# A change to a kernel

A Trainium2 kernel in Tile for eight cores. Each change is traced through the code before it is run; then its result is given, and at the end why.

## The inputs

From the reference program:

~~~python
D_MODEL = 1024
BATCH = 1
SEQ = 512
DEPTH = 1
D_MIX = D_MODEL
D_POOL = D_MIX // 2
D_CONV = D_MIX - D_POOL
POOL_WINDOWS = (2, 4, 8, 16)
N_POOL_GROUPS = len(POOL_WINDOWS)
POOL_GROUP_DIM = D_POOL // N_POOL_GROUPS
N_CONV_HEADS = 8
CONV_WIDTH = 3
D_IN_PROJ = D_POOL + 3 * D_CONV
N_EXPERTS = 32
TOP_K = 4
D_FF = D_MODEL
SWIGLU_LIMIT = 7.0
SWIGLU_ALPHA = 1.702
EXPERT_BLOCK = 128
PLE_DIM = 256
DEEPNORM_ALPHA = (2.0 * DEPTH) ** 0.25
DEEPNORM_BETA = (8.0 * DEPTH) ** -0.25
LN_EPS = 1e-5
kernel_name = "hybrid_pool_shortconv_moe_deepnorm"
_first_inputs = setup_float32
_narrow_inputs = setup_float32
~~~

The reference program's inputs, by name, type and shape, before any split over the cores:

~~~text
x: bfloat16 [1, 512, 1024]
p: bfloat16 [1, 1, 512, 256]
w_in: bfloat16 [1, 1024, 2048]
pool_mix: bfloat16 [1, 4, 128, 128]
pool_scale: bfloat16 [1, 512]
conv_w: bfloat16 [1, 3, 512]
w_out: bfloat16 [1, 1024, 1024]
ln1_g: bfloat16 [1, 1024]
ln1_b: bfloat16 [1, 1024]
router_w: bfloat16 [1, 1024, 32]
router_b: bfloat16 [1, 32]
w_gate_up: bfloat16 [1, 32, 1024, 2048]
b_gate_up: bfloat16 [1, 32, 2048]
w_down: bfloat16 [1, 32, 1024, 1024]
b_down: bfloat16 [1, 32, 1024]
ln2_g: bfloat16 [1, 1024]
ln2_b: bfloat16 [1, 1024]
ple_proj: bfloat16 [1, 256, 1024]
ple_gate_w: bfloat16 [1, 1024, 1024]
ple_gate_b: bfloat16 [1, 1024]
ln3_g: bfloat16 [1, 1024]
ln3_b: bfloat16 [1, 1024]
~~~

## The kernel

This version passes the check below.

~~~python
import numpy as np
import ml_dtypes
import concourse.bass as bass
import concourse.tile as tile
from concourse import mybir
BF = mybir.dt.bfloat16
F32 = mybir.dt.float32
ALU = mybir.AluOpType
ACTF = mybir.ActivationFunctionType
PSUM = bass.MemoryType.PSUM
SYNC = mybir.DependencyInfo(mybir.DependencyClass.Sync, mybir.DependencyReason.DATA)
AX = ("core_a", "core_b", "hbm")
ALPHA = 2.0 ** 0.25
S = 96
NE = 4
EPS = 1e-5
DEPTH = 5
def input_shard_spec():
    return {
        "w_gate_up": (None, AX, None, None),
        "b_gate_up": (None, AX, None),
        "w_down": (None, AX, None, None),
        "b_down": (None, AX, None),
    }
def _tables():
    bf = ml_dtypes.bfloat16
    ident = np.eye(128)
    t = np.arange(128)
    upper = (t[:, None] < t[None, :]).astype(np.float64)
    ones = np.ones((128, 128))
    sel = np.zeros((128, 4, 64))
    for p in range(128):
        for n in range(4):
            sel[p, n, n * 16 + p % 16] = 1.0
    avg = np.zeros((128, 128))
    for p in range(128):
        avg[p, p % 64] = 1.0 / 1024
        avg[p, p % 64 + 64] = 1.0 / 1024
    iota = np.broadcast_to(np.arange(S), (128, S))
    base = np.concatenate([ident, upper, ones, sel.reshape(128, 256), avg, iota], axis=1)
    pms = np.zeros((8, 128, 384))
    for r in range(8):
        w = (2, 4, 8, 16)[r // 2]
        pm = np.zeros((128, 3, 128))
        for tt in range(128):
            cnt = min(tt + 1, w)
            for k in range(w):
                if tt - k >= 0:
                    pm[tt - k, 0, tt] += 1.0 / cnt
                    pm[tt - k, 1, tt] += 1.0 / w
                else:
                    pm[tt - k + 128, 2, tt] += 1.0 / w
            pm[tt, 0, tt] -= 1.0
            pm[tt, 1, tt] -= 1.0
        pms[r] = pm.reshape(128, 384)
    return base.astype(bf), pms.astype(bf)
def kernel(tc, ins, outs):
    nc = tc.nc
    out = outs[0]
    cb_np, pm_np = _tables()
    cb_d = nc.inline_tensor(cb_np, name="cst_bf")
    pm_d = nc.inline_tensor(pm_np, name="cst_pool")
    x = ins["x"][0]
    w_in = ins["w_in"][0]
    w_out = ins["w_out"][0]
    wgu = ins["w_gate_up"][0]
    wdn = ins["w_down"][0]
    G8 = [list(range(8))]
    from contextlib import ExitStack
    with ExitStack() as st:
        wp = st.enter_context(tc.tile_pool(name="wring", bufs=12))
        cp = st.enter_context(tc.tile_pool(name="const", bufs=1))
        pp = st.enter_context(tc.tile_pool(name="psum", bufs=2, space=PSUM))
        recv1 = cp.tile([128, 4, 1024], BF, name="recv1")
        x1 = cp.tile([128, 2, 4, 512], BF, name="x1")
        gall = cp.tile([128, 4, 32], F32, name="gall")
        recv2 = cp.tile([128, 4, 1024], BF, name="recv2")
        every = cp.tile([128, 4, 1024], BF, name="every")
        cc = st.enter_context(tc.collective(
            replica_groups=G8, shared_outs=[recv1[:], x1[:], gall[:], recv2[:], every[:]], sems=8))
        sem = cc.sems
        pid = nc.partition_id()
        g = pid // 2
        chain = []
        def wdma(o, i):
            d = nc.sync.dma_start(out=o, in_=i)
            if len(chain) >= DEPTH:
                tc.add_manual_dep(d.ins, chain[-DEPTH].ins.name, SYNC, reason="throttle")
            chain.append(d)
            for _ in range(2 if len(chain) % 2 else 0):
                if pend:
                    nc.sync.dma_start(out=pend[0][0], in_=pend[0][1])
                    pend.pop(0)
            return d
        def after(i, *pre):
            for p_ in pre:
                tc.add_manual_dep(i.ins, p_.ins.name, SYNC, reason="order")
            return i
        stA = ExitStack()
        ap_ = stA.enter_context(tc.tile_pool(name="phaseA", bufs=1))
        xb = ap_.tile([128, 4, 1024], BF, name="xb")
        x_v = x.rearrange("(n p) d -> p n d", p=128)
        NCB = 768 + S
        cb = cp.tile([128, NCB], BF, name="cb")
        w_in_v = w_in.rearrange("(k p) (s c) -> p k s c", p=128, s=4)
        wi = {}
        for s_ in range(4):
            wi[s_] = ap_.tile([128, 8, 64], BF, name=f"wi{s_}")
        def wi_load(eng, s_):
            eng.dma_start(out=wi[s_][:], in_=w_in_v[:, :, s_, bass.ds(pid * 64, 64)])
        nc.scalar.dma_start(out=cb[:], in_=cb_d[:, :])
        nc.sync.dma_start(out=xb[:, 0:2], in_=x_v[:, 0:2])
        nc.sync.dma_start(out=xb[:, 2:4], in_=x_v[:, 2:4])
        wi_load(nc.scalar, 0)
        wi_load(nc.sync, 2)
        pm = ap_.tile([128, 3, 128], BF, name="pm")
        nc.scalar.dma_start(out=pm[:], in_=pm_d[bass.ds(pid, 1), :, :].squeeze(0).rearrange("p (i t) -> p i t", i=3))
        wi_load(nc.sync, 3)
        wi_load(nc.sync, 1)
        ident = cb[:, 0:128]
        upper = cb[:, 128:256]
        ones = cb[:, 256:384]
        vec1 = ap_.tile([4, 128], BF, name="vec1")
        cwv = ins["conv_w"][0][:, bass.ds(pid * 64, 64)]
        nc.gpsimd.dma_start(out=vec1[0:3, 0:64], in_=cwv)
        nc.gpsimd.dma_start(out=vec1[0:3, 64:128], in_=cwv)
        nc.gpsimd.dma_start(out=vec1[3:4, :], in_=ins["pool_scale"][:, bass.ds(g * 128, 128)])
        pmix = ap_.tile([64, 128], BF, name="pmix")
        nc.gpsimd.dma_start(out=pmix[:], in_=ins["pool_mix"][0].rearrange("g c d -> (g c) d")[bass.ds(pid * 64, 64), :])
        wo_p = ap_.tile([128, 1024], BF, name="wo_p")
        nc.sync.dma_start(out=wo_p[:], in_=w_out[bass.ds(g * 128, 128), :])
        wo_c = ap_.tile([128, 1024], BF, name="wo_c")
        for hh in range(2):
            nc.sync.dma_start(out=wo_c[64 * hh:64 * hh + 64, :], in_=w_out[bass.ds(pid * 64 + 512, 64), :])
        pend = []
        rw = ap_.tile([128, 8, 32], BF, name="rw")
        pend.append((rw[:], ins["router_w"][0].rearrange("(k p) e -> p k e", p=128)))
        vec = ap_.tile([80, 128], BF, name="vec")
        pend.append((vec[64:72, :], ins["ln1_g"][0].rearrange("(k c) -> k c", c=128)))
        pend.append((vec[72:80, :], ins["ln1_b"][0].rearrange("(k c) -> k c", c=128)))
        pend.append((vec[0:64, :], ins["b_gate_up"][0].rearrange("e (f c) -> (e f) c", c=128)))
        rb = ap_.tile([1, 32], BF, name="rb")
        pend.append((rb[:], ins["router_b"][:, :]))
        xo = cp.tile([128, 512], BF, name="xo")
        xo_v = x.rearrange("(n r j) d -> r n j d", n=4, r=8)
        for hh in range(2):
            pend.append((xo[64 * hh:64 * hh + 64, :], xo_v[bass.ds(pid, 1), :, :, 512 * hh:512 * hh + 512].squeeze(0)))
        bc = {}
        def bc_load(nm, pool=cp):
            t = pool.tile([128, 512], BF, name="bc_" + nm, bufs=1)
            bc[nm] = t
            return t[:], ins[nm][0].rearrange("(h f) -> h f", h=2).unsqueeze(1).to_broadcast([2, 64, 512])
        pend.append(bc_load("ln1_g"))
        pend.append(bc_load("ln1_b"))
        avgf = cp.tile([128, 128], F32, name="avgf")
        identf = cp.tile([128, 128], F32, name="identf")
        onesf = cp.tile([128, 64], F32, name="onesf")
        iota = cp.tile([128, S], F32, name="iota")
        mhalf = cp.tile([128, 1], F32, name="mhalf")
        nc.gpsimd.memset(onesf[:], 1.0)
        nc.gpsimd.memset(mhalf[:], -0.5)
        nc.gpsimd.tensor_copy(identf[:], ident)
        nc.gpsimd.tensor_copy(avgf[:], cb[:, 640:768])
        nc.gpsimd.tensor_scalar(iota[:], cb[:, 768:768 + S], -2000.0, None, ALU.add)
        gu_t, dn_t = {}, {}
        def load_gu(e, c):
            src = wgu[e].rearrange("(k p) (u f) -> p k u f", p=128, u=2)
            t = wp.tile([128, 8, 2, 256], BF, name="wch", tag="wch")
            gu_t[e, c] = t
            for u in range(2):
                for q in range(2):
                    wdma(t[:, 4 * q:4 * q + 4, u, :], src[:, 4 * q:4 * q + 4, u, 256 * c:256 * c + 256])
        def load_dn(e, d):
            src = wdn[e].rearrange("(f p) d -> p f d", p=128)
            t = wp.tile([128, 8, 512], BF, name="wch", tag="wch")
            dn_t[e, d] = t
            for q in range(4):
                wdma(t[:, 2 * q:2 * q + 2, :], src[:, 2 * q:2 * q + 2, 512 * d:512 * d + 512])
        for e in range(2):
            for c in range(4):
                load_gu(e, c)
            for d in range(2):
                load_dn(e, d)
        dumz = ap_.tile([128, 512], BF, name="dumz")
        nc.vector.memset(dumz[:], 0.0)
        wps = pp.tile([128, 512], F32, name="y", tag="y")
        for _ in range(8):
            nc.tensor.matmul(wps[:], dumz[:, 0:128], dumz[:], start=True, stop=True)
        xT = ap_.tile([128, 8, 514], BF, name="xT")
        nc.vector.memset(xT[:, :, 0:2], 0.0)
        for n in range(4):
            for q in range(2):
                ps = pp.tile([128, 4, 128], BF, name="tp", tag=("tp", "cmb")[q])
                for k in range(4):
                    kk = 4 * q + k
                    nc.tensor.transpose(ps[:, k, :], xb[:, n, 128 * kk:128 * kk + 128], ident)
                dst = xT[:, 4 * q:4 * q + 4, 2 + 128 * n:130 + 128 * n]
                if q == 0:
                    nc.vector.tensor_copy(dst, ps[:])
                else:
                    nc.scalar.copy(dst, ps[:])
        v_ps = pp.tile([128, 4, 64], F32, name="gu", tag="gu")
        for n in range(4):
            for k in range(8):
                vlast = nc.tensor.matmul(v_ps[:, n, :], xT[:, k, 2 + 128 * n:130 + 128 * n], wi[0][:, k, :], start=(k == 0), stop=(k == 7))
        ps = pp.tile([128, 4], BF, name="tp", tag="tp")
        after(nc.tensor.transpose(ps[:], vec1[:], ident[0:4, 0:4]), vlast)
        vc1 = ap_.tile([128, 4], F32, name="vc1")
        nc.vector.tensor_copy(vc1[:], ps[:])
        diag = ap_.tile([128, 3, 128], BF, name="diag")
        for q in range(3):
            nc.vector.tensor_scalar(diag[:, q, :], ident, vc1[:, q:q + 1], None, ALU.mult)
        v_sb = ap_.tile([128, 4, 64], BF, name="v_sb")
        nc.scalar.copy(v_sb[:], v_ps[:])
        def chan(dst, w, lo, cnt):
            for k in range(8):
                for hh in range(2):
                    nc.tensor.matmul(dst[64 * hh:64 * hh + 64, 0:cnt], w[:, k, :], xT[:, k, lo + 256 * hh:lo + 256 * hh + cnt], start=(k == 0), stop=(k == 7))
        c_ps = pp.tile([128, 258], F32, name="y", tag="y")
        chan(c_ps, wi[2], 0, 258)
        c_sb = ap_.tile([128, 258], F32, name="c_sb")
        nc.scalar.copy(c_sb[:], c_ps[:])
        d_ps = pp.tile([64, 4, 128], F32, name="cmb", tag="cmb")
        for n in range(4):
            nc.tensor.matmul(d_ps[:, n, :], v_sb[:, n, :], pm[:, min(n, 1), :], start=True, stop=(n == 0))
            if n:
                nc.tensor.matmul(d_ps[:, n, :], v_sb[:, n - 1, :], pm[:, 2, :], start=False, stop=True)
        vv_ps = pp.tile([128, 258], F32, name="y", tag="y")
        chan(vv_ps, wi[3], 0, 258)
        dT = ap_.tile([64, 4, 128], BF, name="dT")
        nc.scalar.copy(dT[:], d_ps[:])
        u_sb = ap_.tile([128, 258], BF, name="u_sb")
        nc.vector.tensor_mul(u_sb[:], vv_ps[:], c_sb[:])
        b_ps = pp.tile([128, 256], F32, name="gu", tag="gu")
        chan(b_ps, wi[1], 2, 256)
        yp_ps = pp.tile([128, 512], F32, name="cmb", tag="cmb")
        nc.tensor.matmul(yp_ps[:], pmix[:], dT[:].rearrange("c n t -> c (n t)"), start=True, stop=True)
        yP = ap_.tile([128, 512], BF, name="yP")
        nc.scalar.activation(yP[:], yp_ps[:], ACTF.Copy, scale=vc1[:, 3:4])
        cv_ps = pp.tile([128, 256], F32, name="tp", tag="tp")
        for k in range(3):
            nc.tensor.matmul(cv_ps[:], diag[:, k, :], u_sb[:, k:256 + k], start=(k == 0), stop=(k == 2))
        b_sb = ap_.tile([128, 256], F32, name="b_sb")
        nc.vector.tensor_copy(b_sb[:], b_ps[:])
        yC = ap_.tile([128, 256], BF, name="yC")
        nc.vector.tensor_mul(yC[:], cv_ps[:], b_sb[:])
        snd1 = ap_.tile([128, 2, 4, 512], BF, name="snd1")
        for d in range(2):
            sl = slice(512 * d, 512 * d + 512)
            for pr in range(2):
                two = []
                for hh in range(2):
                    n = pr + 2 * hh
                    ps = pp.tile([128, 512], F32, name="gu", tag=("gu", "y")[hh])
                    two.append((n, hh, ps))
                    nc.tensor.matmul(ps[:], yP[:, 128 * n:128 * n + 128], wo_p[:, sl], start=True, stop=False)
                for n, hh, ps in two:
                    nc.tensor.matmul(ps[:], yC[64 * hh:64 * hh + 64, 128 * pr:128 * pr + 128], wo_c[64 * hh:64 * hh + 64, sl], start=False, stop=True)
                for n, hh, ps in two:
                    if hh == 0:
                        nc.vector.tensor_copy(snd1[:, d, n, :], ps[:])
                    else:
                        nc.scalar.copy(snd1[:, d, n, :], ps[:])
            cc.remote_dma_broadcast_einops(recv1[:, :, sl], snd1[:, d], remote_sem=sem[d], rearrange="R (S j) n f -> S (R j) n f")
            cc.wait_inc(sem[d], 16, acquire=[recv1[:, :, sl]])
        ps = pp.tile([128, 80], BF, name="tp", tag="tp")
        nc.tensor.transpose(ps[:], vec[:], ident[0:80, 0:80])
        vcol = cp.tile([128, 80], F32, name="vcol")
        nc.vector.tensor_copy(vcol[:], ps[:])
        rwg = ap_.tile([128, 8, 32], F32, name="rwg")
        nc.vector.tensor_tensor(rwg[:], rw[:], vcol[:, 64:72].unsqueeze(2).to_broadcast([128, 8, 32]), ALU.mult)
        rwb = ap_.tile([128, 8, 32], F32, name="rwb")
        nc.vector.tensor_tensor(rwb[:], rw[:], vcol[:, 72:80].unsqueeze(2).to_broadcast([128, 8, 32]), ALU.mult)
        rbf = ap_.tile([1, 32], F32, name="rbf")
        nc.vector.tensor_copy(rbf[:], rb[:])
        cps = pp.tile([64, 2, 32], F32, name="tp", tag="tp")
        for k in range(8):
            nc.tensor.matmul(cps[:, 0, :], onesf[:, 0:64], rwg[:, k, :], start=(k == 0), stop=(k == 7))
        for k in range(8):
            nc.tensor.matmul(cps[:, 1, :], onesf[:, 0:64], rwb[:, k, :], start=(k == 0), stop=False)
        nc.tensor.matmul(cps[:, 1, :], onesf[0:1, 0:64], rbf[:], start=False, stop=True)
        c10 = ap_.tile([64, 2, 32], F32, name="c10")
        nc.vector.tensor_copy(c10[:], cps[:])
        dum = ap_.tile([64, 1], F32, name="dum")
        nc.scalar.activation(dum[:], c10[:, 0, 0:1], ACTF.Exp)
        def gather_own(recv):
            zp = pp.tile([128, 512], F32, name="cmb", tag="cmb")
            for hh in range(2):
                for n in range(4):
                    nc.tensor.matmul(zp[64 * hh:64 * hh + 64, :], cb[:, 384 + 64 * n:448 + 64 * n], recv[:, n, 512 * hh:512 * hh + 512], start=(n == 0), stop=(n == 3))
            return zp
        def zbuf(pool, nm):
            z = pool.tile([128, 513], F32, name=nm, bufs=1)
            nc.gpsimd.memset(z[:, 512:513], float(np.sqrt(512 * EPS)))
            return z
        def ln(pool, z, s2, gb, bb, outs_):
            nc.vector.tensor_scalar(s2[:, 2:3], s2[:, 0:1], -1.0, None, ALU.mult)
            sq = pool.tile([128, 513], BF, name="sq", tag="sq", bufs=1)
            nc.scalar.activation(sq[:], z[:], ACTF.Square, accum_out=s2[:, 1:2])
            mp = pp.tile([128, 3], F32, name="tp", tag="tp")
            mp_i = nc.tensor.matmul(mp[:], avgf[:], s2[:], start=True, stop=True)
            var = pool.tile([128, 1], F32, name="var", tag="var")
            nc.vector.tensor_scalar(var[:], mp[:, 0:1], mp[:, 2:3], mp[:, 1:2], ALU.mult, ALU.add)
            rstd = pool.tile([128, 1], F32, name="rstd", tag="rstd")
            nc.gpsimd.tensor_tensor(rstd[:], var[:], mhalf[:], ALU.pow)
            zg = pool.tile([128, 512], F32, name="zg", tag="zg", bufs=1)
            nc.vector.scalar_tensor_tensor(zg[:], z[:, 0:512], mp[:, 0:1], gb[:], ALU.subtract, ALU.mult)
            for o, cols in outs_:
                nc.vector.scalar_tensor_tensor(o[:, cols], zg[:, cols], rstd[:], bb[:, cols], ALU.mult, ALU.add)
            return mp, rstd, zg, mp_i
        lo, hi, full = slice(0, 256), slice(256, 512), slice(0, 512)
        def warm(cnt):
            wps = pp.tile([128, 512], F32, name="gu", tag="gu")
            for _ in range(cnt):
                nc.tensor.matmul(wps[:], cb[:, 0:128], cb[:, 0:512], start=True, stop=True)
        z = zbuf(ap_, "z")
        warm(8)
        zp = gather_own(recv1)
        s2 = cp.tile([128, 3], F32, name="s2a")
        nc.vector.scalar_tensor_tensor(z[:, 0:512], xo[:], ALPHA, zp[:], ALU.mult, ALU.add, accum_out=s2[:, 0:1])
        zT = []
        for q in range(2):
            ztp = pp.tile([128, 2, 128], F32, name="y", tag="y")
            for j in range(2):
                jj = 2 * q + j
                nc.tensor.transpose(ztp[:, j, :], z[:, 128 * jj:128 * jj + 128], identf[:])
            zTq = ap_.tile([128, 2, 128], F32, name=f"zT{q}")
            zT.append(zTq)
            nc.vector.tensor_copy(zTq[:], ztp[:])
        x1b = ap_.tile([128, 512], BF, name="x1b")
        x1f = cp.tile([128, 512], F32, name="x1f")
        ms, rstd, zg, _ = ln(ap_, z, s2, bc["ln1_g"], bc["ln1_b"], [])
        lp = pp.tile([64, 32], F32, name="gu", tag="gu")
        order = [0, 1, 4, 5, 2, 3, 6, 7]
        for k in order:
            nc.tensor.matmul(lp[:], zT[k % 4 // 2][:, k % 2, 64 * (k // 4):64 * (k // 4) + 64], rwg[:, k, :], start=(k == 0), stop=(k == 7))
        t1 = ap_.tile([64, 32], F32, name="t1")
        nc.vector.scalar_tensor_tensor(t1[:], c10[:, 0, :], ms[0:64, 2:3], lp[:], ALU.mult, ALU.add)
        lg = ap_.tile([64, 32], F32, name="lg")
        nc.vector.scalar_tensor_tensor(lg[:], t1[:], rstd[0:64, :], c10[:, 1, :], ALU.mult, ALU.add)
        mx = ap_.tile([64, 8], F32, name="mx")
        nc.vector.max(mx[:], lg[:])
        nm = ap_.tile([64, 1], F32, name="nm")
        nm_i = nc.vector.tensor_scalar(nm[:], mx[:, 0:1], -1.0, None, ALU.mult)
        ex = ap_.tile([64, 32], F32, name="ex")
        nc.scalar.activation(ex[:], lg[:], ACTF.Exp, bias=nm[:])
        dum2 = ap_.tile([64, 1], F32, name="dum2")
        nc.scalar.activation(dum2[:], ex[:, 0:1], ACTF.Sigmoid)
        after(nc.vector.scalar_tensor_tensor(x1b[:], zg[:], rstd[:], bc["ln1_b"][:], ALU.mult, ALU.add), nm_i)
        ssum = ap_.tile([64, 1], F32, name="ssum")
        exm = ap_.tile([64, 32], F32, name="exm")
        nc.vector.scalar_tensor_tensor(exm[:], lg[:], mx[:, 3:4], ex[:], ALU.is_ge, ALU.mult, accum_out=ssum[:])
        rs = ap_.tile([64, 1], F32, name="rs")
        nc.vector.reciprocal(rs[:], ssum[:])
        gown = ap_.tile([64, 32], F32, name="gown")
        gown_i = nc.vector.tensor_scalar(gown[:], exm[:], rs[:], None, ALU.mult)
        cc.remote_dma_broadcast_einops(gall[:], gown[:], remote_sem=sem[3], repeat="R (n j) f -> S (R j) n f", sizes={"n": 4})
        cc.remote_dma_broadcast_einops(x1[:], x1b[:], remote_sem=sem[2], repeat="R (h n j) f -> S (R j) h n f", sizes={"n": 4, "h": 2})
        cc.wait_inc(sem[3], 16, acquire=[gall[:]])
        cc.wait_inc(sem[2], 16, acquire=[x1[:]])
        vpid = nc.vector.partition_id()
        gl = cp.tile([128, 4, NE], F32, name="gl")
        nc.vector.tensor_copy(gl[:], gall[:, :, bass.ds(vpid * NE, NE)])
        ml = cp.tile([128, 4, NE], BF, name="ml")
        nc.vector.tensor_scalar(ml[:], gl[:], 0.0, None, ALU.is_gt)
        po_ps = pp.tile([128, 4, NE], F32, name="y", tag="y")
        for n in range(4):
            for i in range(n):
                nc.tensor.matmul(po_ps[:, n, :], ones, ml[:, i, :], start=(i == 0), stop=False)
            nc.tensor.matmul(po_ps[:, n, :], upper, ml[:, n, :], start=(n == 0), stop=True)
        tot_ps = pp.tile([128, NE], F32, name="gu", tag="gu")
        for n in range(4):
            po_last = nc.tensor.matmul(tot_ps[:], ones, ml[:, n, :], start=(n == 0), stop=(n == 3))
        wps = pp.tile([128, 512], F32, name="cmb", tag="cmb")
        for _ in range(5):
            after(nc.tensor.matmul(wps[:], cb[:, 0:128], cb[:, 0:512], start=True, stop=True), po_last)
        pm_ = cp.tile([128, 4, NE], F32, name="pm_")
        nc.vector.scalar_tensor_tensor(pm_[:], ml[:], -2000.0, po_ps[:], ALU.mult, ALU.add)
        Sd = cp.tile([128, NE, 4, S], BF, name="Sd")
        Gt = cp.tile([128, NE, 512], BF, name="Gt")
        def mk_Sd(e, *pre, dst=None, pos=None):
            dst = Sd[:, e] if dst is None else dst
            pos = pm_ if pos is None else pos
            after(nc.vector.tensor_tensor(dst, iota[:].unsqueeze(1).to_broadcast([128, 4, S]),
                                          pos[:, :, e:e + 1].to_broadcast([128, 4, S]), ALU.is_equal), *pre)
        def mk_Gt(e, *pre, src=None, dst=None):
            src = Sd[:, e] if src is None else src
            dst = Gt[:, e] if dst is None else dst
            Sg = sp.tile([128, 4, S + 1], BF, name="Sg", tag="Sg")
            after(nc.vector.tensor_tensor(Sg[:, :, 0:S], src, gl[:, :, e:e + 1].to_broadcast([128, 4, S]), ALU.mult), *pre)
            nc.vector.tensor_copy(Sg[:, :, S:S + 1], gl[:, :, e:e + 1])
            ps = pp.tile([128, 4, 128], BF, name="tp", tag="tp")
            for n in range(4):
                nc.tensor.transpose(ps[0:S + 1, n, :], Sg[:, n, :], ident)
            nc.scalar.copy(dst[0:S + 1].rearrange("p (n t) -> p n t", n=4), ps[0:S + 1])
        mk_Sd(0)
        over = cp.tile([1, 2], F32, name="over")
        flag = cp.tile([1, 1], mybir.dt.int32, name="flag")
        nc.vector.tensor_reduce(over[:, 0:1], tot_ps[0:1, :], mybir.AxisListType.X, ALU.max)
        nc.vector.tensor_scalar(flag[:], over[:, 0:1], S + 0.5, None, ALU.is_gt)
        after(nc.vector.scalar_tensor_tensor(x1f[:], zg[:], rstd[:], bc["ln1_b"][:], ALU.mult, ALU.add), gown_i)
        stA.close()
        sp = st.enter_context(tc.tile_pool(name="phaseB", bufs=2, reuse_waits="tile"))
        ysb = sp.tile([128, NE, 1024], BF, name="ysb", bufs=1)
        nc.gpsimd.dma_start(out=ysb[96:97, :, :], in_=ins["b_down"][:, :, :])
        for nm in ("ln2_g", "ln2_b", "ln3_g", "ln3_b"):
            o_, i_ = bc_load(nm, sp)
            nc.gpsimd.dma_start(out=o_, in_=i_)
        pgb = cp.tile([1, 1024], BF, name="pgb")
        nc.gpsimd.dma_start(out=pgb[:], in_=ins["ple_gate_b"][:, :])
        pown = cp.tile([64, 256], BF, name="pown")
        nc.gpsimd.dma_start(out=pown[:], in_=ins["p"][0, 0].rearrange("(n r j) d -> r n j d", n=4, r=8)[bass.ds(pid, 1)].squeeze(0))
        acc = sp.tile([128, 2, 4, 512], BF, name="acc", bufs=1)
        snd2 = sp.tile([128, 2, 4, 512], BF, name="snd2", bufs=1)
        nc.gpsimd.memset(acc[:], 0.0)
        def gather(src):
            xbT = sp.tile([128, 8, S], BF, name="xbT", tag="xbT")
            for q in range(2):
                ps = pp.tile([128, 4, S], F32, name="gu", tag="gu")
                for k in range(4):
                    for n in range(4):
                        nc.tensor.matmul(ps[:, k, :], x1[:, q, n, 128 * k:128 * k + 128], src[:, n, :], start=(n == 0), stop=(n == 3))
                if q == 0:
                    nc.scalar.copy(xbT[:, 0:4, :], ps[:])
                else:
                    ev = nc.vector.tensor_copy(xbT[:, 4:8, :], ps[:])
            return xbT, ev
        def swiglu(e, c, wt, xbT, hT):
            bias = vcol[:, 16 * e:16 * e + 16].rearrange("p (u f) -> p u f", u=2)
            ps = pp.tile([128, 2, 2, S], F32, name="gu", tag="gu")
            for u in range(2):
                for f in range(2):
                    for k in range(8):
                        nc.tensor.matmul(ps[:, u, f, :], wt[:, k, u, 128 * f:128 * f + 128], xbT[:, k, :], start=(k == 0), stop=(k == 7))
            tb = sp.tile([128, 2, 2, S], BF, name="tb", tag="tb")
            nc.vector.tensor_tensor(tb[:], ps[:], bias[:, :, 2 * c:2 * c + 2].unsqueeze(3).to_broadcast([128, 2, 2, S]), ALU.add)
            gt = sp.tile([128, 2, S], BF, name="gt", tag="gt")
            nc.vector.tensor_scalar(gt[:], tb[:, 0], 7.0, None, ALU.min)
            sg = sp.tile([128, 2, S], BF, name="sg", tag="sg")
            nc.scalar.activation(sg[:], gt[:], ACTF.Sigmoid, scale=1.702)
            ut = sp.tile([128, 2, S], BF, name="ut", tag="ut")
            nc.vector.tensor_scalar(ut[:], tb[:, 1], 7.0, -7.0, ALU.min, ALU.max)
            nc.vector.tensor_mul(gt[:], gt[:], sg[:])
            nc.vector.scalar_tensor_tensor(hT[:, 2 * c:2 * c + 2, :], ut[:], 1.0, gt[:], ALU.add, ALU.mult)
        def down(hT, wt, dst):
            ps = pp.tile([128, 512], F32, name="y", tag="y")
            for f in range(8):
                nc.tensor.matmul(ps[0:S, :], hT[:, f, :], wt[:, f, :], start=(f == 0), stop=(f == 7))
            nc.scalar.copy(dst, ps[0:S, :])
        rv = nc.values_load(flag[:], min_val=0, max_val=1, skip_runtime_bounds_check_because="the result of a comparison is 0 or 1")
        with tc.If(rv != 0):
            pos2 = sp.tile([128, 4, NE], F32, name="pos2", bufs=1)
            nc.vector.tensor_copy(pos2[:], pm_[:])
            with tc.For_i(0, (512 - 1) // S, 1):
                nc.vector.tensor_scalar(pos2[:], pos2[:], float(-S), None, ALU.add)
                stg = snd2[:].rearrange("p d n f -> p (d n f)")
                for e in range(NE):
                    Sd2 = sp.tile([128, 4, S], BF, name="Sd2", bufs=1)
                    Gt2 = sp.tile([128, 512], BF, name="Gt2", bufs=1)
                    y2 = sp.tile([128, 1024], BF, name="y2", bufs=1)
                    mk_Sd(e, dst=Sd2[:], pos=pos2)
                    mk_Gt(e, src=Sd2[:], dst=Gt2)
                    xbT, _ = gather(Sd2)
                    hT = sp.tile([128, 8, S], BF, name="hT", tag="hT")
                    src = wgu[e].rearrange("(k p) (u f) -> p k u f", p=128, u=2)
                    gus = stg.rearrange("p (k u f) -> p k u f", k=8, u=2)
                    for c in range(4):
                        for u in range(2):
                            nc.sync.dma_start(out=gus[:, :, u, :], in_=src[:, :, u, 256 * c:256 * c + 256])
                        swiglu(e, c, gus, xbT, hT)
                    dns = stg.rearrange("p (f d) -> p f d", f=8)
                    for d in range(2):
                        nc.sync.dma_start(out=dns, in_=wdn[e].rearrange("(f p) d -> p f d", p=128)[:, :, 512 * d:512 * d + 512])
                        down(hT, dns, y2[0:S, 512 * d:512 * d + 512])
                        for n in range(4):
                            ps = pp.tile([128, 512], F32, name="cmb", tag="cmb")
                            nc.tensor.matmul(ps[:], Gt2[0:S, 128 * n:128 * n + 128], y2[0:S, 512 * d:512 * d + 512], start=True, stop=True)
                            nc.vector.tensor_add(acc[:, d, n, :], ps[:], acc[:, d, n, :])
        for e in range(2, NE):
            for c in range(4):
                load_gu(e, c)
            for d in range(2):
                load_dn(e, d)
        pg_t = []
        pg_v = ins["ple_gate_w"][0].rearrange("(k p) d -> p k d", p=128)
        plep = wp.tile([128, 2, 1024], BF, name="wch", tag="wch")
        wdma(plep[:], ins["ple_proj"][0].rearrange("(k p) d -> p k d", p=128))
        def load_pg(q, *pre):
            t = wp.tile([128, 4, 1024], BF, name="wch", tag="wch")
            pg_t.append(t)
            for qq in range(2):
                after(wdma(t[:, 2 * qq:2 * qq + 2, :], pg_v[:, 4 * q + 2 * qq:4 * q + 2 * qq + 2, :]), *pre)
        def combine(es, d):
            sl = slice(512 * d, 512 * d + 512)
            last = es[-1] == NE - 1
            for n in range(4):
                ps = pp.tile([128, 512], F32, name="cmb", tag=("gu", "cmb")[n % 2] if last else "cmb")
                seq = [(Gt[0:S + 1, ee, 128 * n:128 * n + 128], ysb[0:S + 1, ee, sl]) for ee in es]
                if last and n % 2 == 0:
                    seq.insert(0, (ident, acc[:, d, n, :]))
                for i, (a_, b_) in enumerate(seq):
                    nc.tensor.matmul(ps[:], a_, b_, start=(i == 0), stop=(i == len(seq) - 1))
                if not last:
                    i_ = nc.vector.tensor_add(acc[:, d, n, :], ps[:], acc[:, d, n, :])
                elif n % 2 == 0:
                    i_ = nc.scalar.copy(snd2[:, d, n, :], ps[:])
                else:
                    i_ = nc.vector.tensor_add(snd2[:, d, n, :], ps[:], acc[:, d, n, :])
            return i_
        xbT, ev = gather(Sd[:, 0])
        for e in range(NE):
            hT = sp.tile([128, 8, S], BF, name="hT", tag="hT")
            if e < NE - 1:
                mk_Sd(e + 1, ev)
            mk_Gt(e, ev)
            for c in range(4):
                swiglu(e, c, gu_t[e, c], xbT, hT)
                if e == 3 and c < 2:
                    combine((0, 1, 2), c)
            if e < NE - 1:
                xbT, ev = gather(Sd[:, e + 1])
            for d in range(2):
                down(hT, dn_t[e, d], ysb[0:S, e, 512 * d:512 * d + 512])
        load_pg(0)
        for d in range(2):
            i_ = combine((3,), d)
            sl = slice(512 * d, 512 * d + 512)
            cc.remote_dma_broadcast_einops(recv2[:, :, sl], snd2[:, d], remote_sem=sem[4 + d], rearrange="R (S j) n f -> S (R j) n f")
            cc.wait_inc(sem[4 + d], 16, acquire=[recv2[:, :, sl]])
        load_pg(1, i_)
        ps = pp.tile([128, 2, 64], BF, name="tp", tag="tp")
        for k in range(2):
            nc.tensor.transpose(ps[:, k, :], pown[:, 128 * k:128 * k + 128], ident[0:64, 0:64])
        pT = cp.tile([128, 2, 64], BF, name="pT")
        nc.vector.tensor_copy(pT[:], ps[:])
        ps = pp.tile([128, 512], F32, name="gu", tag="gu")
        for k in range(2):
            for hh in range(2):
                nc.tensor.matmul(ps[64 * hh:64 * hh + 64, :], pT[:, k, :], plep[:, k, 512 * hh:512 * hh + 512], start=(k == 0), stop=(k == 1))
        ple = sp.tile([128, 512], BF, name="ple", bufs=1)
        nc.vector.tensor_copy(ple[:], ps[:])
        gps = pp.tile([128, 512], F32, name="gu", tag="gu")
        for hh in range(2):
            nc.tensor.matmul(gps[64 * hh:64 * hh + 64, :], ones[0:1, 0:64], pgb[0:1, 512 * hh:512 * hh + 512], start=True, stop=False)
        z2 = zbuf(sp, "z2")
        zp = gather_own(recv2)
        s2b = sp.tile([128, 3], F32, name="s2b", bufs=1)
        nc.vector.scalar_tensor_tensor(z2[:, 0:512], x1f[:], ALPHA, zp[:], ALU.mult, ALU.add, accum_out=s2b[:, 0:1])
        x2b = sp.tile([128, 512], BF, name="x2b", bufs=1)
        x2f = sp.tile([128, 512], F32, name="x2f", bufs=1)
        *_, mp_i = ln(sp, z2, s2b, bc["ln2_g"], bc["ln2_b"], [(x2b, lo), (x2b, hi), (x2f, full)])
        wps = pp.tile([128, 512], F32, name="y", tag="y")
        for _ in range(4):
            after(nc.tensor.matmul(wps[:], cb[:, 0:128], cb[:, 0:512], start=True, stop=True), mp_i)
        x2T = sp.tile([128, 4, 128], BF, name="x2T", bufs=1)
        for q in range(2):
            ps = pp.tile([128, 2, 128], BF, name="tp", tag="tp")
            for j in range(2):
                jj = 2 * q + j
                nc.tensor.transpose(ps[:, j, :], x2b[:, 128 * jj:128 * jj + 128], ident)
            nc.scalar.copy(x2T[:, 2 * q:2 * q + 2, :], ps[:])
        order = [0, 1, 4, 5, 2, 3, 6, 7]
        for k in order:
            for hh in range(2):
                nc.tensor.matmul(gps[64 * hh:64 * hh + 64, :], x2T[:, k % 4, 64 * (k // 4):64 * (k // 4) + 64], pg_t[k // 4][:, k % 4, 512 * hh:512 * hh + 512], start=False, stop=(k == 7))
        sgm = sp.tile([128, 512], F32, name="sgm", bufs=1)
        for cols in (lo, hi):
            nc.scalar.activation(sgm[:, cols], gps[:, cols], ACTF.Sigmoid)
            nc.vector.tensor_mul(sgm[:, cols], sgm[:, cols], ple[:, cols])
        w3 = zbuf(sp, "w3")
        s2c = sp.tile([128, 3], F32, name="s2c", bufs=1)
        nc.vector.scalar_tensor_tensor(w3[:, 0:512], x2f[:], ALPHA, sgm[:], ALU.mult, ALU.add, accum_out=s2c[:, 0:1])
        o = sp.tile([128, 512], BF, name="o", bufs=1)
        ln(sp, w3, s2c, bc["ln3_g"], bc["ln3_b"], [(o, full)])
        o_v = out[0].rearrange("(n p) d -> p n d", p=128)
        for hh in range(2):
            sl = slice(512 * hh, 512 * hh + 512)
            cc.remote_dma_broadcast_einops(every[:, :, sl], o[64 * hh:64 * hh + 64, :], remote_sem=sem[6 + hh], repeat="R (n j) f -> S (R j) n f", sizes={"n": 4})
            cc.wait_inc(sem[6 + hh], 16, acquire=[every[:, :, sl]])
            (nc.sync, nc.scalar)[hh].dma_start(out=o_v[:, :, sl], in_=every[:, :, sl])
~~~

## The check

Each version is built for the chip and then run in the instruction-level simulator with its race detector on. The run must end, and the outputs must be finite and agree with the reference within bounds. A version can fail by a data race, a semaphore race, a deadlock, NaN or inf, wrong values, a read of memory that it has not written, or a refusal by the build. The simulator fills memory that was never written with NaN and refuses most reads of bytes that still belong to an earlier tile. Tile gives a tile its slot at its first write; tiles of one tag take their slots in the order in which the code first writes them, while other ready work may be reordered; a deadlock over slots is found when the kernel is built.

## Change 1, to the kernel above

~~~diff
--- before.py
+++ after.py
@@ -11,7 +11,7 @@
 SYNC = mybir.DependencyInfo(mybir.DependencyClass.Sync, mybir.DependencyReason.DATA)
 AX = ("core_a", "core_b", "hbm")
 ALPHA = 2.0 ** 0.25
-S = 96
+S = 64
 NE = 4
 EPS = 1e-5
 DEPTH = 5
@@ -402,7 +402,7 @@
         stA.close()
         sp = st.enter_context(tc.tile_pool(name="phaseB", bufs=2, reuse_waits="tile"))
         ysb = sp.tile([128, NE, 1024], BF, name="ysb", bufs=1)
-        nc.gpsimd.dma_start(out=ysb[96:97, :, :], in_=ins["b_down"][:, :, :])
+        nc.gpsimd.dma_start(out=ysb[S:S + 1, :, :], in_=ins["b_down"][:, :, :])
         for nm in ("ln2_g", "ln2_b", "ln3_g", "ln3_b"):
             o_, i_ = bc_load(nm, sp)
             nc.gpsimd.dma_start(out=o_, in_=i_)
~~~

### Trace

1. Hunks.
 - Hunk 1: `S = 96` becomes 64. This touches `_tables` (iota columns), `NCB`, `iota`, `Sd`, `Sg`, `xbT`, `hT`, the swiglu tiles, row ranges `0:S` and `0:S + 1`, the overflow flag, the trip count and the `pos2` step.
 - Hunk 2: the `b_down` DMA moves from `ysb[96:97]` to `ysb[S:S + 1]`, which is row 64.

2. Constant table. The columns before iota are 128+128+128+256+128 = 768, plus 64 gives 832. `NCB = 768 + S` is 832 too, and `cb[:, 768:768 + S]` reads the last 64. The integers 0..63 are exact in bf16. After `-2000.0`, `iota` holds -2000..-1937 in F32. The tables agree.

3. Does the bias row still meet its factor? `mk_Gt` writes `Sg[:, :, 0:S]` and then `Sg[:, :, S:S + 1]`, so column 64 is the gate. The transposes fill `ps[0:65]` and the copy fills `Gt` rows 0..64. `down` fills `ysb[0:64]`, and the DMA fills row 64. `combine` reads `[0:S + 1]` on both sides. All 65 rows have writers, and no `down` write overlaps row 64. Hunk 2 is needed: row 96 would have left row 64 unwritten.

4. Operand legality. The new row slices start at partition 0 for the engines; only a DMA addresses partition 64. Each `Sg[:, n, :]` starts at 65·n bf16 elements, an even byte address, which the Trainium skill's SBUF page allows by element alignment. Transpose output rows hold 128 bf16 elements, an even unit-step run on a 4-byte boundary.

5. PSUM sizes. `gather` uses 4·64·4 = 1024 B, swiglu's `[128, 2, 2, S]` also 1024 B, and both fit one 2 KiB bank. Does a later `start` destroy an earlier column group? Each k (or u,f) group ends before the next starts. The Trainium skill's PSUM page says `first_mm` clears bits over the bank, not data, so finished columns stay.

6. K and M. `down` has K=128, M=64 and writes `ps[0:64]`, all of what `copy(dst, ps[0:S, :])` reads. `combine` has K=65, from row 0. Overflow uses `Gt2[0:S]`, K=64, also from row 0, with one matmul per bank filling. No two different row tiles compete for one bank there.

7. Capacity. 512 tokens × 4 choices over 32 experts average 64, so some expert with more than 64 tokens is to be expected and `tc.If(rv != 0)` will likely be taken. The flag compares the largest total with 64.5: 64 stays out, 65 goes in. The overflow path must therefore be right.

8. Overflow indices. `pm_` is -2000 plus the exclusive prefix for a selected token, and 0..512 for others. `(512 - 1) // 64` is 7 trips. Trip 1 subtracts 64 and matches positions 64..127; trip 4 covers 256..319; trip 7 subtracts 448 and covers 448..511. With the main pass 0..63 all 512 are covered once. Unselected values never fall below -448, so they cannot match -1937 or lower.

9. Overflow storage. `stg` has 2·4·512 = 4096 columns; `gus` is 8·2·256 = 4096 and `dns` 8·512 = 4096, independent of S. Is `snd2` clobbered while still needed? The DMA, matmul reads and next DMA act on one tile, whose dependencies Tile orders; `combine((3,), d)` later writes every `snd2[:, d, n, :]` before sending. `acc` is zeroed by `nc.gpsimd.memset(acc[:], 0.0)` first.

10. Overflow values. Empty slots have zero `xbT` columns, hence finite bias-only activations, and zero `Gt2` rows. `y2[0:S]` is fully written for both d. Bias is not added twice, because this path uses `Gt2[0:S]` without row 64. `acc` takes extra bf16 roundings, though the sum is otherwise the same. The last `combine` includes `acc` through `ident` for even n and through `tensor_add` for odd n.

11. Can different branches on different cores hang? The `If` contains no `cc` call; sends and waits on `sem[4]`, `sem[5]` follow on every core. An early peer write lands in `recv2`, which the loop does not touch. The ring holds 12 tiles from experts 0 and 1 before the branch; the loop takes none of `wch`, and later loads follow it. The printed lines do not show how loop semaphore resets treat `cc.sems`; that remains a small risk, with run length.

12. Space shrinks everywhere S occurs. No new tag is added, and tile write order is unchanged.

13. No fault is found. The riskiest new access is `ysb[0:S + 1, ee, sl]`, closed by the DMA into `ysb[S:S + 1, :, :]`; the riskiest path is the overflow loop, closed by seven trips covering 64..511. The forecast is a pass, probably slower.

Verdict before the run: it passes the check (chance of passing: 80 in 100).

### Result

The version passed the check.

## Why change 1 passed

A near version read memory that it had not written, or went out of bounds:

~~~text
concourse.bass_interp.WorkerFailure: Worker process crashed during simulation: 1 (exit code 1), 2 (exit code 1), 3 (exit code 1), 4 (exit code 1), 5 (exit code 1), 6 (exit code 1), 7 (exit code 1), 8 (exit code 1)
Worker 1 raised RuntimeError: Attempt to read data for sbuf tensor ysb_602 (id: 90) accessed memory that's potentially conflicting with
- xb_121 (line 101, id: 11)
(The other workers' errors are in this exception's `raised`, and on stderr.)
~~~

From that version to this one:

~~~diff
--- before.py
+++ after.py
@@ -12,5 +12,5 @@
 AX = ("core_a", "core_b", "hbm")
 ALPHA = 2.0 ** 0.25
-S = 48
+S = 64
 NE = 4
 EPS = 1e-5
@@ -403,5 +403,5 @@
         sp = st.enter_context(tc.tile_pool(name="phaseB", bufs=2, reuse_waits="tile"))
         ysb = sp.tile([128, NE, 1024], BF, name="ysb", bufs=1)
-        nc.gpsimd.dma_start(out=ysb[96:97, :, :], in_=ins["b_down"][:, :, :])
+        nc.gpsimd.dma_start(out=ysb[S:S + 1, :, :], in_=ins["b_down"][:, :, :])
         for nm in ("ln2_g", "ln2_b", "ln3_g", "ln3_b"):
             o_, i_ = bc_load(nm, sp)
~~~

The riskiest place is the bias row of `ysb`. `mk_Gt` puts the gate in column `S` of `Sg`, so after the transposes it sits in row `S` of `Gt`. `combine` multiplies `Gt[0:S + 1, ...]` by `ysb[0:S + 1, ee, sl]`. `down` writes only `ysb[0:S, ...]`, so row `S` of `ysb` needs another writer. With S = 64 that writer is `out=ysb[S:S + 1, :, :]`, which fills row 64 for all four experts. Rows 0..64 are then all written. The rule, that most reads of bytes still belonging to an earlier tile are refused, comes from the check.

The near version shows what this line prevents. There S = 48 with the row fixed as `ysb[96:97]`: `down` fills rows 0..47, the DMA fills row 96, and `combine` reads rows 0..48. Row 48 has no writer. The message names `ysb_602` conflicting with `xb_121`, a phase A tile; the row is not printed, but by the code row 48 is the only row of `ysb` that is read without a writer. In the S = 96 kernel the literal 96 equalled S.

The other dependents of S follow it: `(512 - 1) // S` gives 7 trips, covering positions 64..511 after the main pass, and `NCB` gives 832 columns. S = 64 with `ysb[96:97]` was not run; by the code it leaves row 64 unwritten.

On a chip. No chip run of this version is shown, and a pass in the simulator leaves that open.

The trace in hindsight. The forecast was right. Step 3 decided it: it gave each of the 65 rows a writer and saw that row 96 would have left row 64 empty.

Step 6 is incomplete where it says "combine has K=65": `seq.insert(0, (ident, acc[:, d, n, :]))` has K = 128 in the last combine at even n. Step 8's "0..512 for others" should be 0..511, since an unselected token has at most 511 selected ones before it; the conclusion stands. Step 12's "Space shrinks everywhere S occurs" is false for PSUM, where each tile in this kernel is padded to one bank.

Step 11 left the loop's semaphore resets open. The pass shows no fault there in this run, but no output says whether the `If` was taken, so the overflow path stays unsettled.

To carry over. When a tile-size constant changes and one extra row is stored just past it, check that the row's writer, the factor's row and the reader's range all follow the constant, with no literal left behind.
